# A change to a kernel

A Trainium2 kernel in raw Bass. Each change is traced through the code before it is run; then its result is given, and at the end why.

## The inputs

From the reference program:

~~~python
D_MODEL = 1024
BATCH = 1
SEQ = 256
DEPTH = 2
CTX_LEN = 256
GRID_W = 64
N_HEADS = 8
HEAD_DIM = 64
ATT_W = N_HEADS * HEAD_DIM
WIN_ROWS = 8
WIN_COLS = 16
HY_W = 512
HY_ORDER = 2
HY_SHORT = 3
HY_EMB = 33
HY_BANDS = (HY_EMB - 1) // 2
HY_FILT = 64
HY_DECAY_TARGET = 1e-2
HY_FAST_PCT = 0.3
HY_SLOW_PCT = 1.5
HY_MAX_DECAY = math.log(HY_DECAY_TARGET) / HY_FAST_PCT
HY_MIN_DECAY = math.log(HY_DECAY_TARGET) / HY_SLOW_PCT
HY_DECAY_SHIFT = 0.05
PROJ_W = 3 * ATT_W + 3 * HY_W + 2 * D_MODEL
D_FF = 2816
N_EXPERTS = 8
TOP_K = 2
N_DENSE = (DEPTH + 1) // 2
N_MOE = DEPTH // 2
N_MOD = 6
EPS = 1e-6
kernel_name = "hybrid_na_hyena_moe_dit_block"
_drawn_inputs = setup_inputs
def setup_inputs(seed: int = 0) -> dict:
    key = jax.random.key(seed)
    ks = jax.random.split(key, 32)
    f32 = jnp.float32
    def nrm(k, shape, s):
        return s * jax.random.normal(k, shape, f32)
    D = D_MODEL
    return {
        'x': nrm(ks[0], (BATCH, SEQ, D), 1.0),
        'c': nrm(ks[1], (BATCH, D), 1.0),
        'ctx': nrm(ks[2], (BATCH, CTX_LEN, D), 1.0),
        'c_ctx': nrm(ks[3], (D,), 1.0),
        'w_mod': nrm(ks[4], (DEPTH, D, N_MOD * D), 0.5 * D ** -0.5),
        'b_mod': nrm(ks[5], (DEPTH, N_MOD * D), 0.02),
        'norm1_g': 1.0 + nrm(ks[6], (DEPTH, D), 0.02),
        'norm2_g': 1.0 + nrm(ks[7], (DEPTH, D), 0.02),
        'w_in': nrm(ks[8], (DEPTH, D, PROJ_W), D ** -0.5),
        'rpb': nrm(ks[9], (DEPTH, N_HEADS, 2 * WIN_ROWS - 1, 2 * WIN_COLS - 1), 0.1),
        'hy_conv_w': nrm(ks[10], (DEPTH, HY_SHORT, 3 * HY_W), HY_SHORT ** -0.5),
        'hy_conv_b': nrm(ks[11], (DEPTH, 3 * HY_W), 0.02),
        'hy_w1': nrm(ks[12], (DEPTH, HY_EMB, HY_FILT), HY_EMB ** -0.5),
        'hy_b1': nrm(ks[13], (DEPTH, HY_FILT), 0.1),
        'hy_w2': nrm(ks[14], (DEPTH, HY_FILT, HY_FILT), HY_FILT ** -0.5),
        'hy_b2': nrm(ks[15], (DEPTH, HY_FILT), 0.1),
        'hy_w3': nrm(ks[16], (DEPTH, HY_FILT, HY_ORDER * HY_W), 0.05 * HY_FILT ** -0.5),
        'hy_freq': 1.0 + nrm(ks[17], (DEPTH, 2, HY_FILT), 0.02),
        'hy_bias': nrm(ks[18], (DEPTH, HY_ORDER, HY_W), 0.5),
        'w_pa': nrm(ks[19], (DEPTH, ATT_W, D), ATT_W ** -0.5),
        'w_pb': nrm(ks[20], (DEPTH, HY_W, D), HY_W ** -0.5),
        'w_o': nrm(ks[21], (DEPTH, D, D), D ** -0.5),
        'ffn_w1': nrm(ks[22], (N_DENSE, D, D_FF), D ** -0.5),
        'ffn_w3': nrm(ks[23], (N_DENSE, D, D_FF), D ** -0.5),
        'ffn_w2': nrm(ks[24], (N_DENSE, D_FF, D), D_FF ** -0.5),
        'moe_router': nrm(ks[25], (N_MOE, D, N_EXPERTS), D ** -0.5),
        'moe_w1': nrm(ks[26], (N_MOE, N_EXPERTS, D, D_FF), D ** -0.5),
        'moe_w3': nrm(ks[27], (N_MOE, N_EXPERTS, D, D_FF), D ** -0.5),
        'moe_w2': nrm(ks[28], (N_MOE, N_EXPERTS, D_FF, D), D_FF ** -0.5),
        'final_g': 1.0 + nrm(ks[29], (D,), 0.02),
    }
def setup_inputs(seed=0):
    import zlib
    import numpy as np
    out = dict(_drawn_inputs(seed))
    spreads = {}
    factors = {'norm1_g': 6.966,
     'norm2_g': 15.917,
     'rpb': 48.185,
     'hy_conv_b': 8.0,
     'hy_b1': 3.435,
     'hy_b2': 2.899,
     'hy_freq': 8.0,
     'final_g': 8.87}
    for name, (base, spread) in spreads.items():
        noise = np.random.default_rng([zlib.crc32(name.encode()), seed]).standard_normal(out[name].shape)
        drawn = base * np.exp(spread * noise) if base else spread * noise
        out[name] = __import__('jax').numpy.asarray(drawn.astype(out[name].dtype))
    for name, factor in factors.items():
        out[name] = (out[name] * factor).astype(out[name].dtype)
    return out
~~~

## The kernel

This version passes the check below. Parts that the changes do not touch are left out, as marked.

~~~python
import math
from contextlib import ExitStack
import numpy as np
import concourse.bass as bass
from concourse import mybir
F32 = mybir.dt.float32
R32 = mybir.dt.float32r
U32 = mybir.dt.uint32
ALU = mybir.AluOpType
ACT = mybir.ActivationFunctionType
AX = mybir.AxisListType.X
P = 128
D = 1024
DK = D // P
L = 256
TOK = 2 * L
PROJ = 5120
ATT_W, HY_W = 512, 512
OFF_U, OFF_GA, OFF_GB = 1536, 3072, 4096
HEADS, HD = 8, 64
GRID, WIN = 64, 16
# ... lines 22 to 25 left out
BLK = 256
NB = FF // BLK
NFFT = 384
BINS = 96
EPS = 1e-6
SCALE = HD ** -0.5
NEG = -1e30
# ... lines 33 to 42 stand in the diff
NU = len(ORDER)
POS = {u: j for j, u in enumerate(ORDER)}
def slot_before(j, slots):
    return j - slots if j >= slots else max(q for q in range(NU) if q % slots == j % slots) - NU
# ... lines 47 to 53 stand in the diff
            base[l][name] = n
            n += count
    return base, n
def build(nc, t, out):
    base, n_units = unit_bases()
    top = ExitStack()
    with top:
        def sem(name):
            return top.enter_context(nc.semaphore(name))
        def sb(stack, name, shape, dt=F32):
            return stack.enter_context(nc.sbuf_tensor(name, shape, dt))
        X = sb(top, "x_residual", [P, DK, TOK])
        ident = sb(top, "ident", [P, P])
        flip = sb(top, "flip", [P, P])
        ones = sb(top, "ones", [P, P])
# ... lines 69 to 85 stand in the diff
        sq = sb(top, "squares", [P, 2, TOK])
        router = sb(top, "router", [P, DK, NE])
        RTH = sb(top, "router_hi", [P, DK, NE], R32)
        RTL = sb(top, "router_lo", [P, DK, NE], R32)
        PS = top.enter_context(nc.psum_tensor("psum", [P, 8, 512], F32))
        st = ExitStack()
# ... lines 92 to 104 stand in the diff
        hy = ExitStack()
        spec = sb(hy, "filter_spectra", [BINS, 2, 5, HY_W])
# ... lines 107 to 112 stand in the diff
        fw1 = sb(fl, "filter_w1", [33, 64])
        fw2 = sb(fl, "filter_w2", [64, 64])
# ... lines 115 to 121 stand in the diff
        Y = sb(cv, "product_spectrum", [BINS, 4, HY_W])
        pt = sb(cv, "product_terms", [BINS, 2, HY_W])
        zt = sb(cv, "conv_sum", [P, 4, L])
        cv.close()
# ... lines 126 to 131 left out
        bias = sb(at, "att_bias", [P, HEADS, 6 * GRID])
        mask = sb(at, "att_mask", [P, 6 * GRID])
        S = sb(at, "scores", [P, 2, TOK])
# ... lines 135 to 154 left out
        EH = sb(mo, "expert_hi", [P, SPLIT, 2048], R32)
# ... lines 156 to 166 left out
        GL = sb(mo, "gathered_lo", [P, DK, P], R32)
# ... lines 168 to 172 left out
        TL = sb(mo, "midT_lo", [P, 2, P], R32)
# ... lines 174 to 185 left out
        tri = sb(mo, "before", [P, P])
        iot = sb(mo, "iota", [P, L])
        mo.close()
        consts_in = sem("consts_in")
        x_in = sem("x_in")
        filt_in = sem("filt_in")
        bias_in = sem("bias_in")
        raw_in = [sem("raw_in0"), sem("raw_in1")]
        hi_done = sem("hi_done")
        lo_done = sem("lo_done")
# ... lines 196 to 207 stand in the diff
        y_t, y_vt, y_d, y_y, y_i, y_z = (sem("y_" + s) for s in ("t", "vt", "d", "y", "i", "z"))
        y_hi, y_lo = sem("y_hi"), sem("y_lo")
        a_s, a_sc, a_ex, a_t, a_pt, a_o = (sem("a_" + s) for s in ("s", "sc", "ex", "t", "pt", "o"))
        a_on, a_ot, a_hi, a_lo = (sem("a_" + s) for s in ("on", "ot", "hi", "lo"))
        a_flip, a_bias = sem("a_flip"), sem("a_bias")
        m_sig, m_sum, m_hi, m_lo = (sem("m_" + s) for s in ("sig", "sum", "hi", "lo"))
        up_silu, up_mid, up_hi, up_lo = (sem("up_" + s) for s in ("silu", "mid", "hi", "lo"))
# ... lines 215 to 226 left out
        evb, n = [{}, {}], 0
# ... lines 228 to 234 left out
        items_before = [0, 16, 32, 48, 56]
        block = top.enter_context(nc.Block())
        @block.sync
        def _(sp):
            def load(u, s, dst, src):
                sp.dma_start(dst, src).then_inc(raw_in[s], 16)
            def free(u):
                if not isinstance(u, int) or u >= 2:
                    sp.wait_ge(lo_done, u - 1)
            def std(w, col):
# ... lines 245 to 260 stand in the diff
                with sp.Fori(0, QKV_U // 2) as i:
                    for s in range(2):
                        free(b["qkv"] + 2 * i + s)
                        load(0, s, raw_std(s), std(t["w_in"][l], (2 * i + s) * BLK))
# ... lines 265 to 275 left out
                if l == 0:
                    with sp.Fori(0, NB) as i:
                        for s, w in enumerate(("ffn_w1", "ffn_w3")):
                            free(b["up"] + 2 * i + s)
# ... lines 280 to 285 stand in the diff
                                 .rearrange("(k p) c -> p k c", p=P))
            sp.wait_ge(lo_done, n_units)
            sp.wait_ge(unit_done, n_units)
            def experts(g):
                with sp.Fori(0, NE) as e:
                    E0 = g * NE + e
                    for j, (kind, b) in enumerate(ORDER):
                        sp.wait_ge(e_lo, NU + NU * E0 + slot_before(j, RAW) + 1)
                        dst = eraw[:, j % RAW, :]
                        if kind < 2:
                            w = t["moe_w1"] if kind == 0 else t["moe_w3"]
                            src = w[bass.ds(e * D, D), b * BLK:(b + 1) * BLK].rearrange("(k p) c -> p k c", p=P)
                            dst = dst.rearrange("p (k c) -> p k c", k=DK)
                        else:
                            src = t["moe_w2"][bass.ds(e * FF + b * BLK, BLK), :].rearrange("(k p) c -> p k c", p=P)
                            dst = dst.rearrange("p (k c) -> p k c", k=2)
                        sp.dma_start(dst, src).then_inc(e_in[j % RAW], 16)
            experts(0)
            sp.wait_ge(flag_ready, 1)
            with sp.If(sp.value_load(overi[0:1, 0:1], min_val=0, max_val=1) == 1):
                experts(1)
            sp.wait_ge(o_ready, DK)
            sp.dma_start(out.rearrange("(k p) t -> p k t", p=P), X[:, :, L:TOK]).then_inc(out_done, 16)
            sp.wait_ge(out_done, 16)
        @block.gpsimd
        def _(pool):
            def load(dst, src, s):
                pool.dma_start(dst, src).then_inc(s, 16)
            small = [(cvec[:], t["cc"]), (ident[:], t["ident"]), (flip[:], t["flip"]), (bmod[:], t["b_mod"]),
                     (g1[:], t["norm1_g"]), (g2[:], t["norm2_g"]), (gf[:], t["final_g"]),
                     (cw[:], t["hy_conv_w"]), (cb[:], t["hy_conv_b"]), (hyb[:], t["hy_bias"]),
                     (router[:], t["moe_router"])]
# ... lines 318 to 335 stand in the diff
                rp = t["rpb"]
                for h in range(HEADS):
                    for half in range(2):
# ... lines 339 to 341 left out
            pool.wait_ge(unit_done, n_units)
# ... lines 343 to 345 left out
        def _(act):
            A = nc.scalar.activation
            def hi(u, s, half):
                act.wait_ge(raw_in[s], 16 * half + 16)
                if not isinstance(u, int) or u >= 2:
                    act.wait_ge(unit_done, u - 1)
                A(WH[:, s, :], raw[:, s, :], ACT.Copy).then_inc(hi_done, 1)
# ... lines 353 to 356 left out
            def ahead_loop(b, i, stride, n):
                u0 = b + n + 2
                hi(u0 + stride * i, n % 2, u0 // 2 + (stride // 2) * i)
            def norm_roots(q):
                c0 = norm_c0[q]
                if q == 0:
                    act.wait_ge(x_in, 32)
                elif q < 4:
                    act.wait_ge(evac, (None, evb[0]["wo"] + WO_U, evb[0]["down"] + DK, evb[1]["wo"] + WO_U)[q])
                for k in range(DK):
                    if 8 * q + k >= 2:
                        act.wait_ge(n_pe, 8 * q + k - 1)
                    if q and k < 2:
                        act.wait_ge(n_lo, items_before[q])
                    A(sq[:, k % 2, c0:TOK], X[:, k, c0:TOK], ACT.Square).then_inc(n_sq, 1)
# ... lines 372 to 377 stand in the diff
                    for s in streams:
# ... lines 379 to 424 stand in the diff
                        ahead_loop(b["u"], i, 2, n)
                        act.wait_ge(unit_done, b["u"] + 2 * i + n + 1)
                        for j in range(2):
# ... lines 428 to 433 stand in the diff
                        act.wait_ge(y_t, n + 1)
                        if n:
# ... lines 436 to 439 left out
                        if o == 1:
                            act.wait_ge(y_z, n + 1)
                            A(OHH[:, :, s * L:(s + 1) * L], zt[:, :, :], ACT.Copy).then_inc(y_hi, 1)
# ... lines 443 to 446 left out
                def probs_out(n, width):
# ... lines 448 to 450 left out
                    A(PT[:, n % 2, 0:width], PS[:, 2 + n % 2, 0:width], ACT.Copy).then_inc(a_pt, 1)
# ... lines 452 to 466 left out
                mb = 4 * l
                if l == 0:
                    act.nop().then_inc(m_sig, 1)
                with act.Fori(0, 2) as i:
                    for n in range(6):
# ... lines 472 to 474 left out
                        if kind < 2:
                            act.wait_ge(m_lo, mb + 2 * i + pair + 1)
                            dst = sga if kind == 0 else sgb
# ... lines 478 to 564 left out
        def _(dve):
            V_ = nc.vector
            TT, TS, STT = V_.tensor_tensor, V_.tensor_scalar, V_.scalar_tensor_tensor
            chain = Chain(dve, dve_chain)
            link = chain.link
# ... lines 570 to 576 stand in the diff
                link(V_.reciprocal(rs[:, c0:TOK], rs[:, c0:TOK]))
                todo = [(k, s) for k in range(DK) for s in streams]
                first = items_before[q]
                def low(j):
                    k, s = todo[j]
# ... lines 582 to 588 stand in the diff
                    if j >= 2:
                        dve.wait_ge(n_lo, it - 1)
                    STT(sq[:, it % 2, 0:L], X[:, k, s * L:(s + 1) * L], scale[:, k, s:s + 1],
# ... lines 592 to 609 stand in the diff
            for l in range(2):
# ... lines 611 to 653 stand in the diff
                    for n in range(2):
                        lo(b["u"] + 2 * i + n + 2, n)
                        for j in range(2):
# ... lines 657 to 659 left out
                            row = U[:, bass.ds(m, 1), :].rearrange("p m (s t) -> p (m s) t", s=2)
# ... lines 661 to 665 left out
                        last.then_inc(evac, 1)
                    chain.exit()
                dve.wait_ge(evac, evb[l]["qkv"])
                for o in range(2):
                    for s in range(l, 2):
# ... lines 671 to 688 left out
                        cols = slice(s * L, (s + 1) * L)
# ... lines 690 to 693 left out
                        dst = zt[:, :, :] if o else U[:, 0:4, cols]
# ... lines 695 to 746 left out
                with dve.Fori(0, 2) as i:
                    chain.enter(i, 2, 2)
                    for n in range(6):
                        pair, kind = n // 3, n % 3
                        lo(b["merge"] + 6 * i + n + 2, n % 2)
                        if kind == 2:
                            q = 4 * l + 2 * i + pair
                            dve.wait_ge(unit_done, b["merge"] + 6 * i + n + 1)
# ... lines 755 to 757 left out
                            TT(sga[:, :, c0:TOK], sga[:, :, c0:TOK], sgb[:, :, c0:TOK], ALU.add).then_inc(m_sum, 1)
                            dve.wait_ge(m_hi, q + 1)
                            mm = bass.ds(2 * (2 * i + pair), 2)
                            TT(ML[:, mm, c0:TOK], sga[:, :, c0:TOK], MH[:, mm, c0:TOK].bitcast(F32), ALU.subtract).then_inc(m_lo, 1)
                    chain.exit()
                for n in range(WO_U):
                    if l == 0 or n < 2:
                        lo(b["wo"] + n + 2, n % 2)
                    dve.wait_ge(unit_done, b["wo"] + n + 1)
                    for j in range(2):
# ... lines 768 to 774 stand in the diff
                    norm_lo(1, SHIFT2, na2, HH, HL)
                    for s_ in (up_mid, up_lo):
                        dve.nop().then_inc(s_, 1)
                    with dve.Fori(0, NB) as i:
# ... lines 779 to 781 left out
                        dve.wait_ge(unit_done, b["up"] + 2 * i + 2)
                        TT(sq[:, :, :], sq[:, :, :], PS[:, 2:4, :], ALU.mult).then_inc(up_mid, 1)
                        dve.wait_ge(up_hi, i + 1)
                        TT(MDL[:, bass.ds(2 * i, 2), :], sq[:, :, :], MDH[:, bass.ds(2 * i, 2), :].bitcast(F32),
                           ALU.subtract).then_inc(up_lo, 1)
                    with dve.Fori(0, DK // 2) as i:
                        for mm in range(2):
                            for s in range(2):
                                lo(b["down"] + 4 * i + 2 * mm + s + 2, s)
                            dve.wait_ge(unit_done, b["down"] + 4 * i + 2 * mm + 2)
                            for s in range(2):
                                cols = slice(s * L, (s + 1) * L)
                                xm = X[:, bass.ds(2 * i + mm, 1), cols].rearrange("p m t -> p (m t)")
# ... lines 795 to 800 stand in the diff
                dve.wait_ge(r_pe, c + 1)
                link(V_.tensor_copy(logits[:, c, :], PS[:, c, 0:NE]))
                link(V_.max(tv[:, c, :], logits[:, c, :]))
                link(V_.max_index(ti[:, c, :], tv[:, c, :], logits[:, c, :]))
                V_.tensor_copy(tif[:, c, :], ti[:, c, :])
                TT(gt[:, c, 0:1], tv[:, c, 1:2], tv[:, c, 0:1], ALU.subtract).then_inc(r_mask, 1)
            dve.wait_ge(bias_in, 16 * 36)
            for c in range(2):
# ... lines 809 to 816 left out
                TT(msk[:, c, :], oh[:, c, 0, :], oh[:, c, 1, :], ALU.add).then_inc(r_mask, 1)
# ... lines 818 to 829 left out
            def experts(g):
# ... lines 831 to 852 left out
                def expert(e, last):
                    E0 = g * NE + e
                    for j, (kind, b) in enumerate(ORDER):
                        if kind == 0 and b:
                            turned(E0, b - 1)
                        if kind == 1:
                            dve.wait_ge(e_silu, NB * E0 + b + 1)
                            dve.wait_ge(e_use, NU + NU * E0 + j + 1)
                            TT(mid[:], sil[:], PS[:, 1, 0:BLK], ALU.mult).then_inc(e_mid, 1)
# ... lines 862 to 870 left out
                    V_.tensor_copy(yexp[:, 512:D], PS[:, 4, :]).then_inc(y_ev, 1)
                    if not last:
                        gathered(E0 + 1)
                    for r in range(4):
# ... lines 875 to 881 stand in the diff
                        for j in range(SPLIT - 2, SPLIT):
                            elo(E0 + 1, j)
# ... lines 884 to 892 left out
            dve.wait_ge(n_rt, 5)
            link(V_.reciprocal(rs[:, L:TOK], rs[:, L:TOK]))
            for k in range(DK):
                STT(X[:, k, L:TOK], X[:, k, L:TOK], gf[:, k:k + 1], rs[:, L:TOK], ALU.mult, ALU.mult).then_inc(o_ready, 1)
        @block.tensor
        def _(pe):
            MM, TR = nc.tensor.matmul, nc.tensor.transpose
# ... lines 900 to 903 left out
            def ready(u):
                pe.wait_ge(lo_done, u + 1)
            def cols(s, k, j):
                a = k * BLK + j * P
                return slice(a, a + P)
            def features(s, banks, c0, xh, xl, ks=range(DK), wk=None):
                for j in range(2):
                    for n, k in enumerate(ks):
                        w = n if wk is None else wk + n
                        last = mm3(PS[:, banks + j, c0:TOK], WH[:, s, cols(s, w, j)], WL[:, s, cols(s, w, j)],
                                   xh[:, k, c0:TOK], xl[:, k, c0:TOK], n == 0, n == len(ks) - 1)
                return last
            def norm_sums(q):
                c0 = norm_c0[q]
# ... lines 918 to 982 stand in the diff
                        if o:
                            pe.wait_ge(y_z, n - (2 - l) + 1)
# ... lines 985 to 1087 left out
                if l == 0:
                    pe.wait_ge(n_lo, items_before[1] + 16)
                    with pe.Fori(0, NB) as i:
                        ready(b["up"] + 2 * i)
                        pe.wait_ge(up_silu, i + 1)
                        features(0, 0, 0, HH, HL).then_inc(unit_done, 1)
                        ready(b["up"] + 2 * i + 1)
                        pe.wait_ge(up_mid, i + 1)
                        features(1, 2, 0, HH, HL).then_inc(unit_done, 1)
                    pe.wait_ge(up_lo, NB + 1)
                    with pe.Fori(0, DK // 2) as i:
                        for mm in range(2):
                            pe.wait_ge(evac, evb[l]["down"] + 2 * i + mm - 1)
                            for s in range(2):
                                ready(b["down"] + 4 * i + 2 * mm + s)
                                for n in range(11):
                                    w = slice(n * P, (n + 1) * P)
                                    k = 11 * s + n
# ... lines 1106 to 1111 stand in the diff
                x_ = slice(c * P, (c + 1) * P)
                for k in range(DK):
                    MM(PS[:, c, 0:NE], RH[:, k, x_], RTH[:, k, :], start=k == 0, stop=False)
# ... lines 1115 to 1122 left out
            MM(PS[:, 6, 0:NE], ones[:], msk[:, 1, :], start=False, stop=True).then_inc(r_rank, 1)
# ... lines 1124 to 1129 left out
            def experts(g):
# ... lines 1131 to 1142 left out
                def gather(e):
                    for q in range(2):
                        for k in range(4):
                            for c in range(2):
                                ins = MM(PS[:, 5 + q, k * P:(k + 1) * P], mo_ht[:, c, (4 * q + k) * P:(4 * q + k + 1) * P],
# ... lines 1148 to 1151 left out
                def up(E0, kind, b):
                    j = POS[(kind, b)]
                    pe.wait_ge(e_lo, NU + NU * E0 + j + 1)
                    for k in range(DK):
# ... lines 1156 to 1159 left out
                        ins = MM(o, GL[:, k, :], EH[:, j % SPLIT, w], start=False, stop=k == DK - 1)
                    ins.then_inc(e_use, 1)
                def turn_mid(E0, b):
                    pe.wait_ge(e_mid, NB * E0 + b + 2)
                    for k in range(2):
                        ins = TR(PS[:, 2, k * P:(k + 1) * P], mid[:, k * P:(k + 1) * P], ident[:])
# ... lines 1166 to 1216 left out
class Chain:
    def __init__(self, eng, sem):
        self.eng, self.sem, self.n, self.i, self.per = eng, sem, 0, None, 0
    def enter(self, i, per, trips):
        self.i, self.per, self.trips, self.start = i, per, trips, self.n
    def exit(self):
        assert self.n - self.start == self.per, (self.n - self.start, self.per)
        self.i, self.n = None, self.start + self.per * self.trips
    def link(self, ins):
        ins.then_inc(self.sem, 1)
        self.n += 1
        self.eng.wait_ge(self.sem, self.n if self.i is None else self.n + self.per * self.i)
# ... lines 1229 to 1235 left out
    decay = np.exp(-dist[:, None] * rates[None, :]) + 0.05
# ... lines 1237 to 1301 left out
~~~

## The check

Each version is built for the chip and then run in the instruction-level simulator with its race detector on. The run must end, and the outputs must be finite and agree with the reference within bounds. A version can fail by a data race, a semaphore race, a deadlock, NaN or inf, wrong values, a read of memory that it has not written, or a refusal by the build. The simulator fills memory that was never written with NaN and refuses most reads of bytes that still belong to an earlier tile. The race detector takes semaphore waits and drains, with what follows from them, as order. Queue order serves between TensorE's matmuls and transposes, except in the row-tile case below; on another engine it does not order a compute instruction's write after an earlier compute instruction's read, whatever the distance. It also counts as data races, when nothing orders them, two engines on one PSUM bank and 32-partition quadrant, reads included; two matmuls from different row tiles of one tiling mode into one bank and quadrant; and two Pool instructions in which different Q7 cores both read or both write the same 16 partitions, the cores being counted from each operand's start partition. A wait on an engine's compute instruction covers its earlier compute instructions. Most reads of SBUF or PSUM bytes last written under another tensor's name are refused, padding included.

## Change 1, to the kernel above

~~~diff
--- before.py
+++ after.py
@@ -33,10 +33,13 @@
 MAGIC = 1.5 * 2.0 ** 23
 TWO_PI_PARTS = (6.28125, 0.0019350051879882812, 3.0199157663446036e-07)
 PI_CLIP = 3.1415925
-TAPB = (0, 1, 5, 6)
+TAPB = (0, 4)
 SCB = (7, 0, 1, 2)
 N_SMALL, N_FILT = 11, 9
 MOD_U, U_U, QKV_U, MERGE_U, WO_U, UP_U, DOWN_U = 24, 6, 6, 12, 4, 22, 16
+MRING = 3
+MCH = 48
+MODB = 4
 SHIFT1, SCALE1, GATE1, SHIFT2, SCALE2, GATE2 = range(6)
 RAW, SPLIT = 6, 4
 ORDER = [(0, 0), (1, 0)] + [u for b in range(1, NB) for u in ((0, b), (1, b), (2, b - 1))] + [(2, NB - 1)]
@@ -47,7 +50,7 @@
 def unit_bases():
     base, n = [{}, {}], 0
     for l in range(2):
-        stages = [("mod", MOD_U), ("u", U_U), ("qkv", QKV_U), ("merge", MERGE_U), ("wo", WO_U)]
+        stages = [("u", U_U), ("qkv", QKV_U), ("merge", MERGE_U), ("wo", WO_U)]
         if l == 0:
             stages += [("up", UP_U), ("down", DOWN_U)]
         for name, count in stages:
@@ -69,17 +72,14 @@
         eps = sb(top, "eps", [P, 1])
         cvec = sb(top, "cvec", [P, DK, 2])
         svec = sb(top, "svec", [P, DK, 2])
-        SH = sb(top, "silu_c_hi", [P, DK, P], R32)
-        SL = sb(top, "silu_c_lo", [P, DK, P], R32)
-        mrow = sb(top, "modulation_rows", [2, 2, BLK])
-        bmod = sb(top, "b_mod", [P, 2, 48])
+        bmod = sb(top, "b_mod", [P, 2 * MCH])
         g1 = sb(top, "norm1_g", [P, 2, DK])
         g2 = sb(top, "norm2_g", [P, 2, DK])
         gf = sb(top, "final_g", [P, DK])
         cw = sb(top, "conv_w", [P, 2, 3, 12])
         cb = sb(top, "conv_b", [P, 2, 12])
         hyb = sb(top, "hyena_bias", [P, 2, 2, 4])
-        mod = sb(top, "modulation", [P, 48, 2])
+        mod = sb(top, "modulation", [P, 2 * MCH, 2])
         na1 = sb(top, "norm1_scale", [P, DK, 2])
         na2 = sb(top, "norm2_scale", [P, DK, 2])
         rs = sb(top, "rms", [P, TOK])
@@ -92,13 +92,15 @@
         raw = sb(st, "raw_units", [P, 2, 2048])
         WH = sb(st, "units_hi", [P, 2, 2048], R32)
         WL = sb(st, "units_lo", [P, 2, 2048], R32)
+        m1 = ExitStack()
+        mraw1 = sb(m1, "mod1_units", [P, MRING, 2048])
+        m1.close()
         HH = sb(st, "h_hi", [P, DK, TOK], R32)
         HL = sb(st, "h_lo", [P, DK, TOK], R32)
         mix = ExitStack()
         fi = ExitStack()
         decay = sb(fi, "decay", [P, 2, 2, HY_W])
         fw3 = sb(fi, "filter_w3", [64, 2, HY_W])
-        taps = sb(fi, "filter_taps", [P, 2, HY_W])
         fi.close()
         OHH = sb(mix, "hyena_out_hi", [P, 4, TOK], R32)
         OHL = sb(mix, "hyena_out_lo", [P, 4, TOK], R32)
@@ -107,6 +109,9 @@
         dftf = sb(hy, "dft_forward", [P, 2, 4 * BINS])
         dftk = sb(hy, "dft_filter", [P, 2, 5 * BINS])
         dfti = sb(hy, "dft_inverse", [BINS, 4, L])
+        m0 = ExitStack()
+        mraw0 = sb(m0, "mod0_units", [P, MRING, 2048])
+        m0.close()
         U = sb(hy, "hyena_u", [P, 12, TOK])
         fl = ExitStack()
         posT = sb(fl, "positions", [33, L])
@@ -115,7 +120,9 @@
         fb = sb(fl, "filter_vectors", [64, 4])
         arg = sb(fl, "sine_argument", [64, 2, L])
         turns = sb(fl, "sine_turns", [64, L])
+        part = sb(fl, "sine_part", [64, L])
         act1 = sb(fl, "filter_act", [64, 2, L])
+        taps = sb(fl, "filter_taps", [P, 2, 2, HY_W])
         fl.close()
         cv = ExitStack()
         VT = sb(cv, "tokens_major", [P, 2, HY_W])
@@ -196,12 +203,12 @@
         unit_done = sem("unit_done")
         evac = sem("evac")
         dve_chain = sem("dve_chain")
-        act_chain = sem("act_chain")
+        pool_chain = sem("pool_chain")
         s_ready = sem("s_ready")
-        sl_ready = sem("sl_ready")
-        md_row, md_tr, md_out = (sem("md_" + n_) for n_ in ("row", "turn", "out"))
+        m_in = [sem(f"m_in{n_}") for n_ in range(MRING)]
+        md_pe, md_out = sem("md_pe"), sem("md_out")
         setup_done = sem("setup_done")
-        f_pe, f_dv, f_ac = sem("f_pe"), sem("f_dv"), sem("f_ac")
+        f_pe, f_po, f_ac, f_dv = (sem("f_" + s) for s in ("pe", "po", "ac", "dv"))
         n_sq, n_pe, n_rt = sem("n_sq"), sem("n_pe"), sem("n_rt")
         n_t, n_hi, n_lo = sem("n_t"), sem("n_hi"), sem("n_lo")
         c_ac = sem("c_ac")
@@ -245,16 +252,21 @@
                 return w[:, bass.ds(col, BLK)].rearrange("(k p) c -> p k c", p=P)
             def raw_std(s):
                 return raw[:, s, :].rearrange("p (k c) -> p k c", k=DK)
+            def mod_load(l, u, n):
+                dst = (mraw0, mraw1)[l][:, n, :].rearrange("p (k c) -> p k c", k=DK)
+                sp.dma_start(dst, std(t["w_mod"][l], u * BLK)).then_inc(m_in[n], 16)
             for l in range(2):
                 b = base[l]
-                for s in range(2):
-                    free(b["mod"] + s)
-                    load(0, s, raw_std(s), std(t["w_mod"][l], BLK * s))
-                with sp.Fori(1, MOD_U // 2) as i:
+                if l == 0:
+                    for n in range(MRING):
+                        mod_load(0, n, n)
                     for s in range(2):
-                        free(b["mod"] + 2 * i + s)
-                        load(0, s, raw_std(s), std(t["w_mod"][l], (2 * i + s) * BLK))
-                with sp.Fori(0, U_U // 2) as i:
+                        load(0, s, raw_std(s), std(t["w_in"][l], OFF_U + s * BLK))
+                    with sp.Fori(1, MOD_U // MRING) as i:
+                        for n in range(MRING):
+                            sp.wait_ge(md_pe, MRING * i + n - MRING + 1)
+                            mod_load(0, MRING * i + n, n)
+                with sp.Fori(1 - l, U_U // 2) as i:
                     for s in range(2):
                         free(b["u"] + 2 * i + s)
                         load(0, s, raw_std(s), std(t["w_in"][l], OFF_U + (2 * i + s) * BLK))
@@ -280,6 +292,11 @@
                             load(0, s, raw_std(s), std(t[w], i * BLK))
                     with sp.Fori(0, DK) as i:
                         for s in range(2):
+                            if s == 1:
+                                sp.wait_ge(unit_done, b["down"])
+                                for n in range(MRING):
+                                    sp.wait_ge(md_pe, MOD_U + MRING * i + n - MRING + 1)
+                                    mod_load(1, MRING * i + n, n)
                             free(b["down"] + 2 * i + s)
                             load(0, s, raw[:, s, 0:11 * P].rearrange("p (k c) -> p k c", k=11),
                                  t["ffn_w2"][s * 11 * P:(s + 1) * 11 * P, bass.ds(i * P, P)]
@@ -318,18 +335,36 @@
             assert len(small) == N_SMALL
             for dst, src in small:
                 load(dst, src, consts_in)
-            load(X[:, :, 0:L], t["ctxT"].rearrange("(k p) t -> p k t", p=P), x_in)
-            load(X[:, :, L:TOK], t["xT"].rearrange("(k p) t -> p k t", p=P), x_in)
+            chain = Chain(pool, pool_chain)
+            link = chain.link
+            TS = nc.gpsimd.tensor_scalar
+            def sine_argument(l, j):
+                pool.wait_ge(f_ac, 14 * l + 2 * j + 1)
+                a = arg[:, j, :]
+                link(TS(a, a, fb[:, 2 * j + 1:2 * j + 2], None, ALU.mult))
+                link(TS(turns[:], a, 1.0 / (2 * math.pi), MAGIC, ALU.mult, ALU.add))
+                link(TS(turns[:], turns[:], MAGIC, None, ALU.subtract))
+                for c in TWO_PI_PARTS:
+                    link(TS(part[:], turns[:], -c, None, ALU.mult))
+                    link(nc.gpsimd.tensor_tensor(a, a, part[:], ALU.add))
+                TS(a, a, PI_CLIP, -PI_CLIP, ALU.min, ALU.max).then_inc(f_po, 1)
             for l in range(2):
                 if l == 1:
-                    pool.wait_ge(unit_done, base[1]["mod"])
+                    pool.wait_ge(unit_done, base[1]["u"])
                     pool.wait_ge(evac, evb[0]["down"] + DK)
-                filt = [(dftf[:], t["dftf"]), (dftk[:], t["dftk"]), (dfti[:], t["dfti"]), (posT[:], t["posT"]),
-                        (decay[:], t["decay"]), (fw1[:], t["hy_w1"][l]), (fw2[:], t["hy_w2"][l]),
-                        (fw3[:], t["hy_w3"][l].rearrange("f (o c) -> f o c", o=2)), (fb[:], t["fvec"][l])]
+                filt = [(posT[:], t["posT"]), (fw1[:], t["hy_w1"][l]), (fw2[:], t["hy_w2"][l]), (fb[:], t["fvec"][l]),
+                        (fw3[:], t["hy_w3"][l].rearrange("f (o c) -> f o c", o=2)),
+                        (decay[:], t["decay"]), (dftk[:], t["dftk"]), (dftf[:], t["dftf"]), (dfti[:], t["dfti"])]
                 assert len(filt) == N_FILT
                 for dst, src in filt:
                     load(dst, src, filt_in)
+                if l == 0:
+                    load(X[:, :, 0:L], t["ctxT"].rearrange("(k p) t -> p k t", p=P), x_in)
+                    load(X[:, :, L:TOK], t["xT"].rearrange("(k p) t -> p k t", p=P), x_in)
+                    pool.wait_ge(consts_in, 16 * N_SMALL)
+                pool.wait_ge(filt_in, 16 * N_FILT * (l + 1))
+                for j in range(2):
+                    sine_argument(l, j)
                 pool.wait_ge(y_z, (4 if l == 0 else 6))
                 pool.wait_ge(y_lo, (2 if l == 0 else 3))
                 load(mask[:], t["mask"], bias_in)
@@ -372,6 +407,7 @@
                 act.wait_ge(n_pe, 8 * q + 8)
                 A(rs[:, c0:TOK], PS[:, 7, c0:TOK], ACT.Sqrt, bias=eps[:, 0:1], scale=1.0 / D).then_inc(n_rt, 1)
             def norm_hi(q, shift, hh):
+                mb = MCH * (q // 2) + shift * DK
                 streams = range(1 if q == 3 else 0, 2)
                 it = items_before[q]
                 for k in range(DK):
@@ -379,46 +415,36 @@
                         act.wait_ge(n_t, it + 1)
                         dst = hh[:, k, 0:L] if q == 3 else hh[:, k, s * L:(s + 1) * L]
                         A(dst, sq[:, it % 2, 0:L], ACT.Identity,
-                          bias=mod[:, shift * DK + k, s:s + 1]).then_inc(n_hi, 1)
+                          bias=mod[:, mb + k, s:s + 1]).then_inc(n_hi, 1)
                         if q == 3:
                             A(mo_h[:, k, :], sq[:, it % 2, 0:L], ACT.Identity,
-                              bias=mod[:, shift * DK + k, s:s + 1]).then_inc(n_hi, 1)
+                              bias=mod[:, mb + k, s:s + 1]).then_inc(n_hi, 1)
                         it += 1
             act.wait_ge(consts_in, 16 * N_SMALL)
-            act.wait_ge(setup_done, 4)
-            A(svec[:], cvec[:], ACT.Silu).then_inc(act_chain, 1)
-            act.wait_ge(act_chain, 1)
-            A(SH[:, :, 0:2], svec[:], ACT.Copy).then_inc(s_ready, 1)
+            act.wait_ge(setup_done, 2)
+            A(svec[:], cvec[:], ACT.Silu).then_inc(s_ready, 1)
             A(RTH[:], router[:], ACT.Copy).then_inc(r_split, 1)
-            cb_seen = 0
+            for s in range(2):
+                hi(s, s, 0)
+            def spectra_out(l):
+                for q in range(10):
+                    act.wait_ge(f_pe, 13 * l + 4 + q)
+                    A(spec[:, q // 5, q % 5, :], PS[0:BINS, q % 8, :], ACT.Copy).then_inc(f_ac, 1)
             conv_items = 0
             att_n = att_q = 0
             for l in range(2):
                 b = base[l]
                 c0 = 0 if l == 0 else L
+                if l == 1:
+                    norm_roots(2)
                 for j in range(2):
-                    act.wait_ge(f_dv, 4 * l + j + 1)
+                    act.wait_ge(f_pe, 13 * l + j + 1)
+                    A(arg[:, j, :], PS[0:64, 6, 0:L], ACT.Identity, bias=fb[:, 2 * j:2 * j + 1]).then_inc(f_ac, 1)
+                    act.wait_ge(f_po, 2 * l + j + 1)
                     A(act1[:, j, :], arg[:, j, :], ACT.Sin).then_inc(f_ac, 1)
-                for o in range(2):
-                    act.wait_ge(f_pe, 5 * l + 4 + o)
-                    for g in range(5):
-                        last = A(spec[:, o, g, :], PS[0:BINS, g, :], ACT.Copy)
-                    last.then_inc(f_ac, 1)
-                def mod_row(i, n):
-                    act.wait_ge(unit_done, b["mod"] + 2 * i + n + 1)
-                    act.wait_ge(md_tr, MOD_U * l + 2 * i + n + 1)
-                    A(mrow[:, n, :], PS[0:2, n, 0:BLK], ACT.Copy).then_inc(md_row, 1)
-                if l == 0:
-                    hi(0, 0, 0)
-                    hi(1, 1, 0)
-                    for n in range(2):
-                        hi(2 + n, n, 1)
-                        mod_row(0, n)
-                with act.Fori(1 - l, MOD_U // 2) as i:
-                    for n in range(2):
-                        ahead_loop(b["mod"], i, 2, n)
-                        mod_row(i, n)
-                norm_roots(2 * l)
+                if l == 0:
+                    norm_roots(0)
+                    spectra_out(0)
                 norm_hi(2 * l, SHIFT1, HH)
                 with act.Fori(0, U_U // 2) as i:
                     for n in range(2):
@@ -428,6 +454,8 @@
                             m = 4 * i + 2 * n + j
                             A(U[:, m, c0:TOK], PS[:, 2 * n + j, c0:TOK], ACT.Identity,
                               bias=cb[:, l, bass.ds(m, 1)], scale=cw[:, l, 1, bass.ds(m, 1)]).then_inc(c_ac, 1)
+                if l == 1:
+                    spectra_out(1)
                 for o in range(2):
                     for s in range(1 if l else 0, 2):
                         n = conv_items
@@ -570,7 +598,15 @@
             def lo(u, s):
                 dve.wait_ge(hi_done, u + 1)
                 TT(WL[:, s, :], raw[:, s, :], WH[:, s, :].bitcast(F32), ALU.subtract).then_inc(lo_done, 1)
-            def norm_lo(q, shift, scale, hh, hl):
+            def mod_out(l, i):
+                for n in range(MRING):
+                    u = MOD_U * l + MRING * i + n
+                    dve.wait_ge(md_pe, u + 1)
+                    m = bass.ds(2 * u, 2)
+                    TT(mod[:, m, :], PS[:, MODB, 4 * n:4 * n + 4].rearrange("p (m s) -> p m s", s=2),
+                       bmod[:, m].unsqueeze(2).to_broadcast([P, 2, 2]), ALU.add).then_inc(md_out, 1)
+            def norm_lo(q, shift, scale, hh, hl, between=None):
+                mb = MCH * (q // 2) + shift * DK
                 c0 = norm_c0[q]
                 streams = range(1 if q == 3 else 0, 2)
                 dve.wait_ge(n_rt, q + 1)
@@ -582,7 +618,7 @@
                     it = first + j
                     dve.wait_ge(n_hi, it + 1 if q < 3 else first + 2 * (j + 1))
                     dst = slice(0, L) if q == 3 else slice(s * L, (s + 1) * L)
-                    STT(hl[:, k, dst], sq[:, it % 2, 0:L], mod[:, shift * DK + k, s:s + 1],
+                    STT(hl[:, k, dst], sq[:, it % 2, 0:L], mod[:, mb + k, s:s + 1],
                         hh[:, k, dst].bitcast(F32), ALU.add, ALU.subtract).then_inc(n_lo, 1)
                 for j, (k, s) in enumerate(todo):
                     it = first + j
@@ -592,18 +628,18 @@
                         rs[:, s * L:(s + 1) * L], ALU.mult, ALU.mult).then_inc(n_t, 1)
                     if j:
                         low(j - 1)
+                    if between:
+                        between(j)
                 low(len(todo) - 1)
             V_.memset(ones[:], 1.0).then_inc(setup_done, 1)
             V_.memset(eps[:], EPS).then_inc(setup_done, 1)
-            V_.memset(SH[:].bitcast(F32), 0.0).then_inc(setup_done, 1)
-            V_.memset(SL[:].bitcast(F32), 0.0).then_inc(setup_done, 1)
-            dve.sem_inc(md_out, 2)
             dve.sem_inc(evac, 2)
-            dve.wait_ge(setup_done, 4)
-            dve.wait_ge(s_ready, 1)
-            TT(SL[:, :, 0:2], svec[:], SH[:, :, 0:2].bitcast(F32), ALU.subtract).then_inc(sl_ready, 1)
+            dve.wait_ge(setup_done, 2)
             dve.wait_ge(r_split, 1)
             TT(RTL[:], router[:], RTH[:].bitcast(F32), ALU.subtract).then_inc(r_split, 1)
+            for s in range(2):
+                lo(s, s)
+            dve.wait_ge(consts_in, 16 * N_SMALL)
             dve.wait_ge(x_in, 32)
             conv_items = conv_c = 0
             att_n = att_q = 0
@@ -611,43 +647,28 @@
                 b = base[l]
                 c0 = 0 if l == 0 else L
                 ns = 2 - l
-                dve.wait_ge(filt_in, 16 * N_FILT * (l + 1))
-                for j in range(2):
-                    dve.wait_ge(f_pe, 5 * l + j + 1)
-                    a = arg[:, j, :]
-                    link(TS(a, PS[0:64, 7, 0:L], fb[:, 2 * j:2 * j + 1], fb[:, 2 * j + 1:2 * j + 2], ALU.add, ALU.mult))
-                    link(TS(turns[:], a, 1.0 / (2 * math.pi), MAGIC, ALU.mult, ALU.add))
-                    link(TS(turns[:], turns[:], MAGIC, None, ALU.subtract))
-                    for c in TWO_PI_PARTS:
-                        link(STT(a, turns[:], -c, a, ALU.mult, ALU.add))
-                    TS(a, a, PI_CLIP, -PI_CLIP, ALU.min, ALU.max).then_inc(f_dv, 1)
-                dve.wait_ge(f_pe, 5 * l + 3)
-                for o in range(2):
-                    if o:
-                        dve.wait_ge(f_pe, 5 * l + 4)
-                    for pc in range(2):
-                        last = TT(taps[:, pc, :], PS[:, TAPB[2 * o + pc], :], decay[:, pc, o, :], ALU.mult)
-                    last.then_inc(f_dv, 1)
-                def mod_out(i, n):
-                    dve.wait_ge(md_tr, MOD_U * l + 2 * i + n + 3)
-                    m = bass.ds(4 * i + 2 * n, 2)
-                    TT(mod[:, m, :], PS[:, 2 + n, 0:4].rearrange("p (m s) -> p m s", s=2),
-                       bmod[:, l, m].unsqueeze(2).to_broadcast([P, 2, 2]), ALU.add).then_inc(md_out, 1)
-                if l == 0:
-                    dve.wait_ge(consts_in, 16 * N_SMALL)
-                    for n in range(4):
-                        lo(n, n % 2)
-                        if n >= 2:
-                            mod_out(0, n - 2)
-                with dve.Fori(1 - l, MOD_U // 2) as i:
-                    for n in range(2):
-                        lo(b["mod"] + 2 * i + n + 2, n)
-                        mod_out(i, n)
-                dve.wait_ge(md_out, 2 + MOD_U * (l + 1))
-                for s in range(2):
-                    link(STT(na1[:, :, s], mod[:, SCALE1 * DK:(SCALE1 + 1) * DK, s], 1.0, g1[:, l, :], ALU.add, ALU.mult))
-                    link(STT(na2[:, :, s], mod[:, SCALE2 * DK:(SCALE2 + 1) * DK, s], 1.0, g2[:, l, :], ALU.add, ALU.mult))
-                norm_lo(2 * l, SHIFT1, na1, HH, HL)
+                def decayed(l):
+                    dve.wait_ge(f_pe, 13 * l + 3)
+                    for o in range(2):
+                        for pc in range(2):
+                            TT(taps[:, o, pc, :], PS[:, TAPB[l] + 2 * o + pc, :], decay[:, pc, o, :],
+                               ALU.mult).then_inc(f_dv, 1)
+                def norm_scale(scale, which, g):
+                    for s in range(2):
+                        link(STT(scale[:, :, s], mod[:, MCH * l + which * DK:MCH * l + (which + 1) * DK, s], 1.0,
+                                 g[:, l, :], ALU.add, ALU.mult))
+                if l == 0:
+                    for i in range(3):
+                        mod_out(0, i)
+                    decayed(0)
+                    dve.wait_ge(md_out, 3 * MRING)
+                norm_scale(na1, SCALE1, g1)
+                norm_lo(2 * l, SHIFT1, na1, HH, HL, lambda j: mod_out(0, 3 + j // 3) if l == 0 and j % 3 == 2 else None)
+                if l == 0:
+                    dve.wait_ge(md_out, MOD_U)
+                if l == 1:
+                    decayed(1)
+                norm_scale(na2, SCALE2, g2)
                 Ust = U[:, :, :].rearrange("p m (s t) -> p m s t", s=2)
                 with dve.Fori(0, U_U // 2) as i:
                     chain.enter(i, 4, U_U // 2)
@@ -768,7 +789,7 @@
                         for s in range(l, 2):
                             m = 2 * n + j
                             cols = slice(s * L, (s + 1) * L)
-                            last = STT(X[:, m, cols], PS[:, 2 * (n % 2) + j, cols], mod[:, GATE1 * DK + m, s:s + 1],
+                            last = STT(X[:, m, cols], PS[:, 2 * (n % 2) + j, cols], mod[:, MCH * l + GATE1 * DK + m, s:s + 1],
                                        X[:, m, cols], ALU.mult, ALU.add)
                     last.then_inc(evac, 1)
                 if l == 0:
@@ -795,6 +816,8 @@
                                 last = STT(xm, PS[:, mm, cols], mod[:, bass.ds(GATE2 * DK + 2 * i + mm, 1), s],
                                            xm, ALU.mult, ALU.add)
                             last.then_inc(evac, 1)
+                            mod_out(1, 2 * i + mm)
+                    dve.wait_ge(md_out, 2 * MOD_U)
                 else:
                     norm_lo(3, SHIFT2, na2, RH, RL)
             for c in range(2):
@@ -875,7 +898,7 @@
                         dve.wait_ge(sc_pe, 4 * E0 + r + 5)
                         for j in range(2):
                             f = 2 * r + j
-                            ins = STT(X[:, f, L:TOK], PS[:, SCB[r], j * L:(j + 1) * L], mod[:, GATE2 * DK + f, 1:2],
+                            ins = STT(X[:, f, L:TOK], PS[:, SCB[r], j * L:(j + 1) * L], mod[:, MCH + GATE2 * DK + f, 1:2],
                                       X[:, f, L:TOK], ALU.mult, ALU.add)
                         ins.then_inc(sc_ev, 1)
                     if not last:
@@ -918,65 +941,73 @@
                 for k in range(DK):
                     pe.wait_ge(n_sq, 8 * q + k + 1)
                     MM(PS[:, 7, c0:TOK], ones[:], sq[:, k % 2, c0:TOK], start=k == 0, stop=k == DK - 1).then_inc(n_pe, 1)
-            pe.wait_ge(setup_done, 4)
+            def mod_units(l, i):
+                for n in range(MRING):
+                    pe.wait_ge(m_in[n], 16 * (MOD_U // MRING * l + i + 1))
+                    if l or not isinstance(i, int) or i:
+                        pe.wait_ge(md_out, MOD_U * l + MRING * i + n - MRING + 1)
+                    for j in range(2):
+                        for k in range(DK):
+                            last = MM(PS[:, MODB, 4 * n + 2 * j:4 * n + 2 * j + 2], (mraw0, mraw1)[l][:, n, cols(0, k, j)],
+                                      svec[:, k, :], start=k == 0, stop=k == DK - 1)
+                    last.then_inc(md_pe, 1)
+            def hyena_inputs(l):
+                with pe.Fori(0, U_U // 2) as i:
+                    for n in range(2):
+                        ready(base[l]["u"] + 2 * i + n)
+                        pe.wait_ge(evac, evb[l]["u"] + 2 * i + n - 1)
+                        features(n, 2 * n, L * l, HH, HL).then_inc(unit_done, 1)
+                pe.wait_ge(evac, evb[l]["qkv"])
+            pe.wait_ge(setup_done, 2)
+            pe.wait_ge(s_ready, 1)
             conv_items = 0
             att_n = att_q = 0
             for l in range(2):
                 b = base[l]
                 c0 = 0 if l == 0 else L
+                if l == 1:
+                    norm_sums(2)
                 pe.wait_ge(filt_in, 16 * N_FILT * (l + 1))
-                MM(PS[0:64, 7, 0:L], fw1[:], posT[:], start=True, stop=True).then_inc(f_pe, 1)
-                pe.wait_ge(f_ac, 4 * l + 1)
-                MM(PS[0:64, 7, 0:L], fw2[:], act1[:, 0, :], start=True, stop=True).then_inc(f_pe, 1)
-                pe.wait_ge(f_ac, 4 * l + 2)
+                MM(PS[0:64, 6, 0:L], fw1[:], posT[:], start=True, stop=True).then_inc(f_pe, 1)
+                if l == 0:
+                    mod_units(0, 0)
+                pe.wait_ge(f_ac, 14 * l + 2)
+                MM(PS[0:64, 6, 0:L], fw2[:], act1[:, 0, :], start=True, stop=True).then_inc(f_pe, 1)
+                if l == 0:
+                    mod_units(0, 1)
+                pe.wait_ge(f_ac, 14 * l + 4)
+                if l == 1:
+                    pe.wait_ge(n_rt, 3)
                 for o in range(2):
                     for pc in range(2):
-                        last = MM(PS[:, TAPB[2 * o + pc], :], act1[:, 1, pc * P:(pc + 1) * P], fw3[:, o, :], start=True, stop=True)
+                        last = MM(PS[:, TAPB[l] + 2 * o + pc, :], act1[:, 1, pc * P:(pc + 1) * P], fw3[:, o, :],
+                                  start=True, stop=True)
                 last.then_inc(f_pe, 1)
-                for o in range(2):
-                    pe.wait_ge(f_dv, 4 * l + 3 + o)
-                    if o:
-                        pe.wait_ge(f_ac, 4 * l + 3)
-                    for g in range(5):
-                        for c in range(2):
-                            last = MM(PS[0:BINS, g, :], dftk[:, c, g * BINS:(g + 1) * BINS], taps[:, c, :], start=c == 0, stop=c == 1)
+                if l == 0:
+                    mod_units(0, 2)
+                    norm_sums(0)
+                    pe.wait_ge(n_rt, 1)
+                    pe.wait_ge(md_out, 3 * MRING)
+                else:
+                    pe.wait_ge(n_lo, items_before[2] + 16)
+                    hyena_inputs(1)
+                pe.wait_ge(f_dv, 4 * l + 4)
+                for q in range(10):
+                    if q >= 8:
+                        pe.wait_ge(f_ac, 14 * l + 4 + q - 7)
+                    o, g = q // 5, q % 5
+                    for c in range(2):
+                        last = MM(PS[0:BINS, q % 8, :], dftk[:, c, g * BINS:(g + 1) * BINS], taps[:, o, c, :],
+                                  start=c == 0, stop=c == 1)
                     last.then_inc(f_pe, 1)
-                pe.wait_ge(sl_ready, 1)
-                pe.wait_ge(f_ac, 4 * l + 4)
-                def mod_unit(u, n):
-                    ready(b["mod"] + u)
-                    for k in range(DK):
-                        w = slice(k * BLK, (k + 1) * BLK)
-                        MM(PS[:, n, 0:BLK], SH[:, k, :], WH[:, n, w], start=k == 0, stop=False)
-                        MM(PS[:, n, 0:BLK], SL[:, k, :], WH[:, n, w], start=False, stop=False)
-                        last = MM(PS[:, n, 0:BLK], SH[:, k, :], WL[:, n, w], start=False, stop=k == DK - 1)
-                    last.then_inc(unit_done, 1)
-                def mod_turn(u, n):
-                    pe.wait_ge(md_row, MOD_U * l + u + 1)
-                    pe.wait_ge(md_out, MOD_U * l + u + 1)
-                    for j in range(2):
-                        last = MM(PS[:, 2 + n, 2 * j:2 * j + 2], mrow[:, n, j * P:(j + 1) * P], ident[0:2, 0:2],
-                                  start=True, stop=True)
-                    last.then_inc(md_tr, 1)
-                if l == 0:
-                    pe.sem_inc(md_tr, 2)
-                mod_unit(0, 0)
-                with pe.Fori(0, MOD_U // 2 - 1) as i:
-                    mod_unit(2 * i + 1, 1)
-                    mod_turn(2 * i, 0)
-                    mod_unit(2 * i + 2, 0)
-                    mod_turn(2 * i + 1, 1)
-                mod_unit(MOD_U - 1, 1)
-                for n in range(2):
-                    mod_turn(MOD_U - 2 + n, n)
-                norm_sums(2 * l)
-                pe.wait_ge(n_lo, items_before[2 * l] + 16)
-                with pe.Fori(0, U_U // 2) as i:
-                    for n in range(2):
-                        ready(b["u"] + 2 * i + n)
-                        pe.wait_ge(evac, evb[l]["u"] + 2 * i + n - 1)
-                        features(n, 2 * n, c0, HH, HL).then_inc(unit_done, 1)
-                pe.wait_ge(evac, evb[l]["qkv"])
+                if l == 0:
+                    pe.wait_ge(f_ac, 9)
+                    with pe.Fori(3, MOD_U // MRING) as i:
+                        mod_units(0, i)
+                    pe.wait_ge(n_lo, 16)
+                pe.wait_ge(f_ac, 14 * l + 14)
+                if l == 0:
+                    hyena_inputs(0)
                 for o in range(2):
                     for s in range(l, 2):
                         n = conv_items
@@ -1106,6 +1137,7 @@
                                     last = mm3(PS[:, mm, :], WH[:, s, w], WL[:, s, w], MDH[:, k, :], MDL[:, k, :],
                                                k == 0, k == FK - 1)
                                 last.then_inc(unit_done, 1)
+                            mod_units(1, 2 * i + mm)
             pe.wait_ge(n_lo, 56)
             pe.wait_ge(r_split, 2)
             for c in range(2):
~~~

### Trace

1. The hunks, in order.
- Constants: `TAPB = (0, 4)`, `MRING = 3`, `MCH = 48`, `MODB = 4`.
- `unit_bases`: the "mod" stage is dropped.
- Buffers: `SH`, `SL`, `mrow` are removed; `bmod` and `mod` widen to 96 chunks; `mraw1` lies over `HH`/`HL`, `mraw0` over `U`; `taps` moves into `fl`; `part` is new.
- Semaphores: `pool_chain`, `m_in[3]`, `md_pe`, `f_po` come in; `act_chain`, `sl_ready`, `md_row`, `md_tr` go.
- SP: modulation loads go straight into the ring, layer 1's inside the down stage.
- Pool: sine range reduction, filter loads reordered.
- ACT: silu, sines, `spectra_out`; the row evacuation goes.
- DVE: `mod_out(l, i)`, `between` in `norm_lo`, `decayed`, `norm_scale`, `MCH` offsets in gates.
- PE: `mod_units`, `hyena_inputs`, filter matmuls over banks 0 to 7, `mod_units(1, ...)` in the down loop.

2. Space. `mraw0` is 3 * 2048 * 4 = 24576 bytes; `U` is 12 * 512 * 4 = 24576 bytes. `mraw0` starts after `dfti`, where `U` starts, so it ends exactly where `fl` begins. The Pool loads of `posT` and the rest do not touch it. `fl` holds about 15.5 KiB, while `VT`, `Y`, `pt`, `zt` of `cv` already take 20 KiB at the same start. `mraw1` fits inside `HH` plus `HL` (32 KiB). No overflow.

3. Ring reuse on SP, layer 0. At i=1, n=0 the wait is `md_pe >= 3*1+0-3+1 = 1`, so unit 0 has been consumed before slot 0 is rewritten. At i=4, n=1 it is 11, so units 0 to 10 are done and slot 1 held unit 10. At i=7, n=2 it is 21, and slot 2 held unit 20. This closes. PE waits `m_in[n] >= 16*(8*l+i+1)`, one load per slot per trip, with the next load of that slot gated by `md_pe`, so no two loads share the count.

4. Does layer 1's ring deadlock in the down stage? SP loads down unit 0, then waits `unit_done >= b["down"]`, which is every up unit. DVE in its last up trip asks for `lo` of down unit 1 before its own multiply. PE's last up unit waits `up_mid >= 11`: one initial nop and ten trips, i=0 to 9. Its `up_silu` wait has the same form. PE therefore finishes up unit 21 without trip 10 of DVE, provided the silu count has the matching initial increment, whose line is left out. For i=1, n=2 SP waits `md_pe >= 24+3+2-2 = 27`, met by `mod_units(1, 0)`, issued after down output 0. No cycle appears. The same `unit_done` wait protects `HH` and `HL`, last read by up matmuls.

5. Filter counts. Per layer `f_ac` gets 4 from the sine stage and 10 from `spectra_out`, 14 in all. PE waits 2, 4, then at q=8 `f_ac >= 5` (bank 0 evacuated) and at q=9 `>= 6`. `f_pe` gets 1+1+1+10 = 13, and ACT waits `13*l+4+q`. `f_po` gets 2 per layer. All agree.

6. Pool's arithmetic. Each step is linked through `pool_chain`, so adjacent Pool instructions wait for completion. The operands are `arg`, `turns`, `part`, `fb`, all SBUF; the PSUM read is left to ACT, with the `fb` bias. `f_ac >= 1` precedes Pool's first step and `f_po >= 1` ACT's sine. Legal and ordered.

7. Modulation products in PSUM. PE writes
`PS[:, MODB, 4 * n + 2 * j:4 * n + 2 * j + 2]`
and DVE reads
`PS[:, MODB, 4 * n:4 * n + 4]`.
All three ring positions are in bank 4: columns 0:4, 4:8, 8:12. Both span 128 partitions, hence all four quadrants. Each matmul group completes before the next begins, so a later `start=True`, which clears bits but not data (the Trainium skill, "PSUM — Partial Sum Buffer"), does not spoil finished columns.

8. Is DVE's read of one position ordered against PE's write of the next? DVE waits `md_pe >= u+1` and reads unit u. PE waits `md_out >= MOD_U*l + 3*i + n - 2` before unit u, that is, only that unit u-3 has been evacuated.
- i=0, layer 0: no `md_out` wait at all. Unit 0 signals `md_pe` = 1; DVE may read columns 0:4 while PE writes unit 1 into 4:8.
- u=4 (i=1, n=1): the wait is `md_out >= 2`, so units 2 and 3 may still be under DVE's read.
- u=13 (i=4, n=1): `md_out >= 11`; the reads of units 11 and 12 are not covered.
- u=23: `md_out >= 21`; units 21 and 22 are not covered.
Columns are disjoint and no byte is clobbered, but the bank and quadrants are the same.

9. Can another wait order the pair? For unit 1, PE waits `m_in[1] >= 16`, a DMA completion issued by SP with no dependence on DVE. DVE's other waits before `mod_out(0, 0)` are `setup_done`, `r_split`, the `lo` conditions, `consts_in`, `x_in`; none depends on PE's unit 1. For unit 4, `m_in[1] >= 32` follows SP's `md_pe >= 2`, which says PE consumed unit 1 and nothing of DVE. Between units 3 and 4 only these waits stand. Nothing orders DVE's read of unit 3 with PE's write of unit 4, in either direction. The Trainium skill's "PSUM — Partial Sum Buffer" says a TensorE write and a VectorE read on one bank and quadrant collide even at disjoint columns, and asks for guarding by bank and quadrant. The check counts this as a data race.

10. Remaining places. Filter matmul q=4 writes bank 4 after `md_out >= 9` and `f_dv >= 4`; `mod_units(0, 3..7)` follow `f_ac >= 9`, which is q=4's evacuation. These close. `between` at j = 2, 5, 8, 11, 14 gives i = 3 to 7, five calls, completing 24. `norm_scale(na1)` reads chunks 8 to 15, units 4 to 7, under `md_out >= 9`. In the down loop outputs use banks 0 and 1, but `mod_units(1, ...)` repeats step 8's fault inside each trip.

11. Weighing. The space, ring, filter counts and visible progress close. The fault is the single `MODB` bank with an evacuation wait three units behind: PE's write of unit u+1 and DVE's read of unit u share bank 4 with no order. It occurs first in the opening modulation units and holds without regard to timing in a detector that goes by semaphores. The forecast is a data race in the form of a PSUM bank conflict.

Verdict before the run: it fails with a data race (chance of passing: 4 in 100).

### Result

The version failed with a data race.

~~~text
PsumBankConflict: PSUM bank conflict (core 0): DVE READ(psum) and the earlier PE WRITE(psum) both use PSUM bank 4, partitions 0-31, and nothing orders them: the earlier instruction is PE instruction #26 and engine DVE is only synchronized with PE instructions through #17.
Prior Instruction I-6002 :  PE Matmult out=[dt.float32@psum_set+2054:[[4096, 128], [1, 2]]] in=[dt.float32@svec_set:[[16, 128], [1, 2]], dt.float32@mod0_units_set+2176:[[6144, 128], [1, 128]]] start_tensor_calc=True stop_tensor_calc=False tile_size=(128, 128) tile_position=(0, 0) 
Current Instruction I-3345 : DVE TensorTensor wait:S[md_pe]>=1 out=[dt.float32@modulation_set:[[192, 128], [1, 4]]] in=[dt.float32@psum_set+2048:[[4096, 128], [1, 4]], dt.float32@b_mod_set:[[96, 128], [1, 2], [0, 2]]] op=AluOpType.add  update:S[md_out]++1
~~~

## Trying a fix

Steps 8 and 9 found this fault: DVE reads `psum+2048`, unit 0's columns of bank 4, after `md_pe>=1`, while PE #26 writes `psum+2054`, the second half of unit 1. This repair evacuates every earlier unit first, without tying the down loop in a cycle; layer 1's taps need it too.

~~~diff
--- before.py
+++ after.py
@@ -293,13 +293,12 @@
                     with sp.Fori(0, DK) as i:
                         for s in range(2):
-                            if s == 1:
-                                sp.wait_ge(unit_done, b["down"])
-                                for n in range(MRING):
-                                    sp.wait_ge(md_pe, MOD_U + MRING * i + n - MRING + 1)
-                                    mod_load(1, MRING * i + n, n)
                             free(b["down"] + 2 * i + s)
                             load(0, s, raw[:, s, 0:11 * P].rearrange("p (k c) -> p k c", k=11),
                                  t["ffn_w2"][s * 11 * P:(s + 1) * 11 * P, bass.ds(i * P, P)]
                                  .rearrange("(k p) c -> p k c", p=P))
+                        sp.wait_ge(unit_done, b["down"])
+                        for n in range(MRING):
+                            sp.wait_ge(md_pe, MOD_U + MRING * i + n - MRING + 1)
+                            mod_load(1, MRING * i + n, n)
             sp.wait_ge(lo_done, n_units)
             sp.wait_ge(unit_done, n_units)
@@ -945,6 +944,6 @@
                 for n in range(MRING):
                     pe.wait_ge(m_in[n], 16 * (MOD_U // MRING * l + i + 1))
-                    if l or not isinstance(i, int) or i:
-                        pe.wait_ge(md_out, MOD_U * l + MRING * i + n - MRING + 1)
+                    if l or not isinstance(i, int) or i or n:
+                        pe.wait_ge(md_out, MOD_U * l + MRING * i + n)
                     for j in range(2):
                         for k in range(DK):
@@ -979,4 +978,5 @@
                 if l == 1:
                     pe.wait_ge(n_rt, 3)
+                    pe.wait_ge(md_out, 2 * MOD_U)
                 for o in range(2):
                     for pc in range(2):
~~~

Unit u now waits `md_out >= u`, so bank 4 has one user. Left where they were, SP's ring waits before down unit 2t+3 would need all of output t's modulation units, while DVE takes that unit's `lo` before `mod_out`: a deadlock. Issuing the down load first breaks it. `md_out >= 48` orders layer 1's taps after the last read. The main risk is a conflict in a left-out stage or a hidden second fault. Chance of passing: 77 in 100.

The patched version passed the check.

The run confirms that the three hunks together end without a race or a deadlock; the version was not run on a chip. The patch cures the fault, giving up the overlap of PE's next modulation unit with DVE's read of the last one. The SP move and the taps wait were not tested alone. One bank per ring position would be another mend, with the other users of the added banks put in order.

## Why change 1 failed

The deciding rule is the check's: two engines on one PSUM bank and 32-partition quadrant, reads included, need an order even at disjoint columns.

The original kernel alternated banks with `PS[:, 2 + n, ...]`, and its `md_out` wait covered unit u-2, the last user of that bank.

On a chip. Harm is possible where the two accesses overlap in time: the skill reports a collision error and mostly wrong data for colliding reads, disjoint columns included.

The trace in hindsight. Steps 7 to 9 decided it, and they hold. Step 8's waits recount correctly: 2, 11 and 21 for units 4, 13 and 23. Step 1 has a slip without effect on the verdict: `bmod` does not widen, since `[P, 2, 48]` already held 96 chunks and is only flattened to `[P, 2 * MCH]`; `mod` alone widens, from 48 chunks to 96.

Step 10 left a second door unopened. In the failing version layer 1's taps use banks 4 to 7 (`TAPB[1]` = 4), and the printed lines bring PE to them without an `md_out` wait, while DVE's `mod_out(1, 7)` comes after the last `evac` increment. That pair is likely unordered too; no run showed it alone. The patched version's `pe.wait_ge(md_out, 2 * MOD_U)` covers it.

Step 4 rested partly on left-out lines, the silu increments. Its finding of no cycle belongs to the three-unit `md_out` wait. The patched version tightens that wait to one unit behind and so moves SP's ring loads behind down unit 2i+1; in that order the run shows no deadlock. It also agrees with the space, counts and Pool arithmetic of steps 2, 3, 5 and 6 in the simulator.

To carry over. When a change packs several in-flight PE results into disjoint columns of one PSUM bank, check that each PE write there is ordered with every other engine's access to that bank and quadrant, by the reuse wait or by another, and not only with the reader of the same columns. When that wait is tightened, trace again for a deadlock every load that waits on the same ring.
